# A change to a kernel

A Trainium2 kernel in raw Bass. Each change is traced through the code before it is run; then its result is given, and at the end why.

## The inputs

From the reference program:

~~~python
D_MODEL = 1024
BATCH = 1
SEQ = 1024
DEPTH = 2
GRID_W = 64
CTX_LEN = 256
EPS = 1e-6
ATTN_QBLOCK = 128
ROPE_BASE = 10000.0
MLA_HEADS = 8
MLA_Q_RANK = 384
MLA_KV_RANK = 256
MLA_NOPE = 64
MLA_ROPE = 32
MLA_V = 64
ROPE_PAIRS = MLA_ROPE // 4
MLSTM_HEADS = 4
MLSTM_DH = 128
MLSTM_CONV = 3
MLSTM_CHUNK = 64
GLA_HEADS = 4
GLA_DK = 64
GLA_DV = 128
GLA_GATE_RANK = 16
GLA_TAU = 16.0
GLA_CHUNK = 64
NA_HEADS = 8
NA_DH = 64
NA_KH = 8
NA_KW = 16
BRANCH_A = MLA_HEADS * MLA_V
BRANCH_B = MLSTM_HEADS * MLSTM_DH
BRANCH_C = GLA_HEADS * GLA_DV
BRANCH_D = NA_HEADS * NA_DH
EVEN_SPLITS = (MLA_Q_RANK, MLA_KV_RANK, MLA_ROPE, BRANCH_B, BRANCH_B, BRANCH_B, BRANCH_B, 4 * MLSTM_HEADS, BRANCH_A + BRANCH_B)
ODD_SPLITS = (GLA_HEADS * GLA_DK, GLA_HEADS * GLA_DK, BRANCH_C, 2 * GLA_GATE_RANK, BRANCH_D, BRANCH_D, BRANCH_D, BRANCH_C + BRANCH_D)
EVEN_IN = sum(EVEN_SPLITS)
ODD_IN = sum(ODD_SPLITS)
DEPTH_2 = 1
N_MEM = 256
MEM_HEADS = 4
MEM_HEAD_DIM = 128
LRU_BLOCK = 64
def setup_inputs(seed=0):
    out = dict(first_inputs(seed))
    for name, value in second_inputs(seed + 1).items():
        if name != "x":
            out[name + "_2"] = value
    return out
def setup_inputs(seed=0):
    import zlib
    import numpy as np
    out = dict(_drawn_inputs(seed))
    spreads = {}
    factors = {'l0_norm': 5.104,
     'l0_b_mod': 2.871,
     'l0_mla_q_norm': 8.0,
     'l0_mla_w_uq': 4.925,
     'l0_mla_kv_norm': 8.0,
     'l0_mlstm_conv_b': 8.0,
     'l0_mlstm_b_i': 8.0,
     'l0_mlstm_norm': 6.343,
     'l1_norm': 3.585,
     'l1_b_mod': 3.457,
     'l1_gla_norm': 7.071,
     'l1_na_rpb': 8.0,
     'g_mix_2': 2.896,
     'b_gate_2': 23.756,
     'conv_b_2': 2.951,
     'b_rg_a_2': 57.2,
     'b_rg_x_2': 54.913,
     'rel_bias_2': 8.0,
     'g_mem_2': 8.0,
     'g_mlp_2': 4.398}
    for name, (base, spread) in spreads.items():
        noise = np.random.default_rng([zlib.crc32(name.encode()), seed]).standard_normal(out[name].shape)
        drawn = base * np.exp(spread * noise) if base else spread * noise
        out[name] = __import__('jax').numpy.asarray(drawn.astype(out[name].dtype))
    for name, factor in factors.items():
        out[name] = (out[name] * factor).astype(out[name].dtype)
    return out
~~~

## The kernel

This version passes the check below. Parts that the changes do not touch are left out, as marked.

~~~python
import math
from contextlib import ExitStack
import numpy as np
import concourse.bass as bass
from concourse import mybir
F32 = mybir.dt.float32
ALU = mybir.AluOpType
ACT = mybir.ActivationFunctionType
AX = mybir.AxisListType.X
P = 128
D = 1024
KD = D // P
NCTX, NLAT = 256, 1024
T = NCTX + NLAT
TT = T // P
# ... lines 16 to 20 left out
class Memory:
    whole, top = None, 0
# ... lines 23 to 33 left out
class Stage:
# ... lines 35 to 41 left out
        Memory.top = self.bottom
        return self.stack.__exit__(*e)
    def sb(self, name, shape, dt=F32):
        words = 1
        for n in shape[1:]:
            words *= n
        a = Memory.whole[0:shape[0], Memory.top:Memory.top + words]
        Memory.top += -(-words // 8) * 8
        assert Memory.top <= WORDS, (self.name, name, Memory.top)
        dims = " ".join(f"d{n}" for n in range(len(shape) - 1))
        return a.rearrange(f"p ({dims}) -> p {dims}", **{f"d{n}": w for n, w in enumerate(shape[1:])})
    def ps(self, name, shape, dt=F32):
        return self.stack.enter_context(self.nc.psum_tensor(f"{self.name}_{name}", shape, dt))
    def sem(self, name):
        self.sems.append(Memory.held.enter_context(self.nc.semaphore(f"{self.name}_{name}")))
        Memory.sems.append(self.sems[-1])
        return self.sems[-1]
    def queue_sem(self, name):
        return Memory.kept.enter_context(self.nc.semaphore(f"{self.name}_{name}"))
    def go_to(self, at):
        assert Memory.top <= at, (Memory.top, at)
        Memory.top = at
# ... lines 64 to 69 left out
        last = nc.tensor.matmul(bank[:, t:t + 1], acc[:, t * P:(t + 1) * P], ones[:, 0:1], start=True, stop=True)
# ... lines 71 to 73 left out
        last = nc.tensor.matmul(bank[:, a * P:(a + 1) * P], rcol[:, t:t + 1].broadcast_to([P, P]), ident[:], start=True, stop=True)
    return last
def thirds():
    return [(0, 512), (512, 512), (1024, 256)]
def halves_of(o, w):
    return [(0, NCTX, 1), (NCTX, w - NCTX, 0)] if o == 0 else [(o, w, 0)]
def modulation(nc, name, io, mod, gain, U, H, rcol, ones, ident, eps, at, h_late, w_first):
    NC = NB = 4
    with Stage(nc, name) as s:
# ... lines 83 to 91 left out
        part = s.sb("part", [P, 2, 512])
# ... lines 93 to 144 left out
        def _(pe):
            def turn(c):
                pe.wait_ge(copied, c + 1)
                for a in range(4):
                    last = nc.tensor.matmul(col[:, 4 * c + a, :], part[:, c % 2, a * P:(a + 1) * P], sel[:], start=True, stop=True)
                last.then_inc(turned, 1)
# ... lines 151 to 171 left out
        def _(dve):
# ... lines 173 to 181 left out
            def copy(c):
                dve.wait_ge(mm_done, c + 1)
                if c >= 2:
                    dve.wait_ge(turned, c - 1)
                nc.vector.tensor_copy(part[:, c % 2, :], acc[:, c % 2, :]).then_inc(copied, 1)
# ... lines 187 to 214 left out
def mlp_block(nc, name, U, H, io, rcol, ones, ident, eps, ahead, ahead_at, last_squares, banks):
# ... lines 216 to 224 left out
    at = {nc_: i for i, nc_ in enumerate(seq)}
    last_of = [max(at[(n, c)] for c in ORDER) for n in range(NS)]
    act_evicts = ("P1", "P5", "P6", "P4")
    by_act, by_dve = {}, {}
# ... lines 229 to 236 left out
    with Stage(nc, name) as s:
# ... lines 238 to 241 left out
        S = s.sb("S", [P, 2, 3, 512])
# ... lines 243 to 298 left out
        def _(pe):
# ... lines 300 to 304 left out
            def product(n, c):
                kind, f, q, h = steps[n]
                o, wd, to = shape_of(n)
# ... lines 308 to 398 left out
        def _(dve):
# ... lines 400 to 449 left out
            def up_square(n, c):
                kind, f, q, h = steps[n]
                row, o = {"P3": (q, 512), "P7": (4 + q, 512), "P2": (q, 0), "P4": (4 + q, 0)}[c]
                to = hid[:, row, o:o + 512]
# ... lines 454 to 470 left out
            def down_event(n, c):
                kind, f, q, h = steps[n]
                o, wd, to = shape_of(n)
# ... lines 474 to 485 left out
            def inverse(h):
                dve.wait_ge(rooted, h + 1)
                nc.vector.reciprocal(rcol[:, 4 * h:4 * h + 4], rcol[:, 4 * h:4 * h + 4]).then_inc(rinvd, 1)
            def finish(h, k):
                if k == 0:
                    dve.wait_ge(spreaded, 2 + h)
                to = acc[:, k, 512 * h:512 * h + 512]
# ... lines 493 to 516 left out
def gemm_tm(nc, name, x, kt, t0, tn, w_dram, n, out_dram):
    with Stage(nc, name) as s:
# ... lines 519 to 540 left out
        def _(act):
            for j in range(tn // P):
# ... lines 543 to 545 left out
                nc.scalar.activation(ev[:, j % 2, :], prod[:, j % 2, 0:n], ACT.Copy).then_inc(free, 1)
# ... lines 547 to 551 left out
    def __init__(self, q, keys, vt, out, bias=None):
        self.q, self.keys, self.vt, self.out, self.bias = q, keys, vt, out, bias
        self.nk = sum(n for _, n in keys)
# ... lines 555 to 558 left out
def mla_stream():
    real = [("t1", 0), ("ckv", 0), ("ckv", 1), ("cq", 0), ("cq", 1), ("cq", 2)] + [("mv", j) for j in range(4)]
    tiles, CH, evc = [], [], [0]
    m = 0
    for ring, ((what, j), (o, w)) in enumerate([(t, c) for c in thirds() for t in real[:2]] + [(t, c) for t in real[2:] for c in thirds()]):
# ... lines 564 to 567 left out
        while m < 32 and ring >= (1 if m < 2 else 3 + 27 * (m // 2) // 16):
            tiles.append(("mod", m))
            CH.append((len(tiles) - 1, "mod", m, 0, 0, None))
            evc.append(evc[-1] + m % 2)
            m += 1
    return tiles, CH, evc
def mla_block(nc, name, U, H, io, v_dram, a_dram, n_dram, f_dram, o_dram, mod, gain, rcol, mod1, ones, ident, eps, ahead, h_late, w_first):
    TILES, CH, evc = mla_stream()
    NT, NCH, NW, NE = len(TILES), len(CH), 7, 2
    end_of = {c[0]: n + 1 for n, c in enumerate(CH)}
    first_of = {c[0]: n for n, c in reversed(list(enumerate(CH)))}
    users = {b: [n for n, c in enumerate(CH) if c[5] == b] for b in range(3)}
    prior = {n: (us[i - 1] if i else None) for us in users.values() for i, n in enumerate(us)}
    mv_chunks = [n for n, c in enumerate(CH) if c[1] == "mv"]
    done_evict = lambda what, j: evc[max(n for n, c in enumerate(CH) if c[1] == what and c[2] == j) + 1]
# ... lines 583 to 599 stand in the diff
    scale = 96 ** -0.5
    with Stage(nc, name) as s:
        area = s.sb("area", [P, 7680 + 5120 + 2560 + 1280 + 6400 + 5120 + 1280])
        def part(o, *dims):
            n = math.prod(dims)
            names = " ".join(f"d{i}" for i in range(len(dims)))
            return area[:, o:o + n].rearrange(f"p ({names}) -> p {names}", **{f"d{i}": d for i, d in enumerate(dims)})
        RING, K, V = 0, 7680, 7680 + 5120
        QS = V + 2560
        LAT = QS + 1280
# ... lines 610 to 616 stand in the diff
        uqw, ukw, uvw = part(WM, 8, 384), part(WM + 3072, 4, 256), part(WM + 4096, 4, 256)
        tab = part(WM + 5120, T)
# ... lines 619 to 631 stand in the diff
        TR, B7 = banks[:, 6], banks[:, 7]
        w_ready = [s.sem(f"w_ready{i}") for i in range(NW)]
        stored = [s.sem(f"stored{i}") for i in range(NE)]
        chunked, evicted = s.sem("chunked"), s.sem("evicted")
        tab_in, zeroed, silued, turned, mod_done = (s.sem(c) for c in ("tab_in", "zeroed", "silued", "turned", "mod_done"))
        misc_in, g_in, g_out, wm_in = (s.queue_sem(c) for c in ("misc_in", "g_in", "g_out", "wm_in"))
        biased, logged, g_max, floored = (s.sem(c) for c in ("biased", "logged", "g_max", "floored"))
# ... lines 639 to 647 stand in the diff
        def _(sp):
# ... lines 649 to 663 left out
            sp.dma_start(tab[0:64, :], io["rope"]).then_inc(tab_in, 16)
            sp.dma_start(tab[64:P, :], io["rope"]).then_inc(tab_in, 16)
# ... lines 666 to 677 left out
            sp.wait_ge(kv_mm, len(KV))
# ... lines 679 to 681 left out
            for g in range(NG):
                j, t = groups[g]
                sp.wait_ge(oev, g + 1)
                sp.dma_start(o_dram[j * P:(j + 1) * P, t * P:(t + 1) * P], stage[:, g % 4, :]).then_inc(o_out[g % 4], 16)
        @block.gpsimd
        def _(pool):
# ... lines 688 to 703 left out
            pool.wait_ge(g_out, 16 * 6)
# ... lines 705 to 710 stand in the diff
                pe.wait_ge(evicted, evc[[n for n, x in enumerate(CH) if x[1] == "mod" and x[2] == 2 * c + 1][0] + 1])
                for a in range(2):
                    last = nc.tensor.matmul(B7[:, 4 * c + 2 * a:4 * c + 2 * a + 2], mpart[:, c % 2, a * P:(a + 1) * P], sel,
                                            start=True, stop=True)
                last.then_inc(turned, 1)
            def mod_tile(n):
                t, _, m, _, _, _ = CH[n]
                c, h = divmod(m, 2)
# ... lines 719 to 752 left out
            def late_sums():
                pe.wait_ge(hadd, 11)
                column_sums(nc, banks[:, 5, 256:512], total, ones, range(4, TT)).then_inc(hsum, 1)
# ... lines 756 to 785 left out
            used = [(mod_done, 1)]
            def take_bank():
                sem, n = used[0]
                pe.wait_ge(sem, n)
            def up_kv(n):
                j, what, o, wd = KV[n]
                if 3 <= n < 6:
                    pe.wait_ge(*((kr_act, 2) if n == 5 else (kr_dve, 1) if n == 4 else (kr_act, 1)))
                elif n >= 6:
                    pe.wait_ge(*((kv_a, kv_act[n - 5]) if n % 2 == 0 else (kv_d, kv_dve[n - 5])))
# ... lines 796 to 803 left out
                last.then_inc(kv_mm, 1)
            def up_q(g):
                j, t = groups[g]
                take_bank()
                for hh in range(2):
                    for kk in range(3):
# ... lines 810 to 877 stand in the diff
                t, what, j, o, wd, bank = CH[n]
                act.wait_ge(chunked, n + 1)
                if what == "mod":
# ... lines 881 to 883 left out
                    nc.scalar.activation(mpart[:, c % 2, :], TR[:, 0:256], ACT.Copy).then_inc(evicted, 1)
# ... lines 885 to 897 left out
                nc.scalar.activation(dst, src, ACT.Copy).then_inc(evicted, 1)
# ... lines 899 to 906 left out
            def root(width, n, m):
# ... lines 908 to 910 left out
                nc.scalar.activation(rinv, SS[:, 0:T], ACT.Sqrt, bias=eps, scale=1.0 / width).then_inc(rooted, 1)
# ... lines 912 to 931 left out
            for n in range(NCH):
                what, j, o = CH[n][1:4]
# ... lines 934 to 940 stand in the diff
                    shift(1)
# ... lines 942 to 948 left out
                if (what, j) == ("cq", 0):
# ... lines 950 to 954 left out
                    nc.scalar.activation(lg, lg, ACT.Ln, bias=1.0).then_inc(logged, 1)
# ... lines 956 to 960 left out
                if (what, j) == ("mv", 0):
                    square(5, 4, 0)
                    act.wait_ge(g_max, 1)
                    nc.scalar.activation(fg, fg, ACT.Exp).then_inc(floored, 1)
# ... lines 965 to 969 left out
            for b in (0, 2):
                o, wd = thirds()[b]
                act.wait_ge(kr_mm, b + 1)
                for hh in range(2):
                    rows = slice(64, P) if hh == 0 else slice(0, 64)
                    for j in range(4):
                        last = nc.scalar.activation(k[rows, j, hh, o:o + wd], banks[rows, b, 0:wd], ACT.Copy)
                last.then_inc(kr_act, 1)
            for n in range(0, len(KV), 2):
                j, what, o, wd = KV[n]
                act.wait_ge(kv_mm, n + 1)
                if what == "k":
                    for hh in range(2):
                        rows = slice(64 * hh, 64 * hh + 64)
                        last = nc.scalar.activation(k[rows, j, hh, o:o + wd], banks[rows, (n + 3) % 6, 0:wd], ACT.Copy)
                else:
# ... lines 986 to 1018 stand in the diff
                dve.wait_ge(g_in, 64)
# ... lines 1020 to 1024 left out
            def scan(dst, d0, d1, op0, op1):
                one = lambda r, a: ones[r, 0:1].broadcast_to([4, a])
                for r, cols, rev in ((slice(0, 4), slice(0, T), False), (slice(32, 36), slice(0, NCTX), True), (slice(32, 36), slice(NCTX, T), True)):
# ... lines 1028 to 1068 left out
            nc.vector.reciprocal(rcol[:, 4:TT], rcol[:, 4:TT]).then_inc(hinv, 1)
# ... lines 1070 to 1076 left out
            dve.wait_ge(tab_in, 32)
            nc.vector.tensor_tensor(t1[0:64, :], t1[0:64, :], tab[0:64, :], ALU.mult).then_inc(roped, 1)
# ... lines 1079 to 1082 left out
            dve.wait_ge(turned, 16)
            for x in range(2):
# ... lines 1085 to 1122 stand in the diff
            dve.wait_ge(kr_mm, b + 1)
            for hh in range(2):
                rows = slice(64, P) if hh == 0 else slice(0, 64)
                for j in range(4):
                    last = nc.vector.tensor_copy(k[rows, j, hh, o:o + wd], banks[rows, b, 0:wd])
            last.then_inc(kr_dve, 1)
            for e in range(NE):
                dve.wait_ge(stored[e], 16 * (len(mv_chunks) // NE))
            for n in range(1, len(KV), 2):
                j, what, o, wd = KV[n]
                dve.wait_ge(kv_mm, n + 1)
                if what == "k":
                    for hh in range(2):
                        rows = slice(64 * hh, 64 * hh + 64)
                        last = nc.vector.tensor_copy(k[rows, j, hh, o:o + wd], banks[rows, (n + 3) % 6, 0:wd])
# ... lines 1138 to 1162 stand in the diff
    head = [("mq", 0), ("mk", 0), ("mo", 0)]
    fills = [[("mq", h), ("mk", h), ("mo", h)] for h in (1, 2, 3)] + [[("z", k) for k in range(3)]]
    tail = [("z", k) for k in range(3, 8)]
    tiles = head + [t for f in fills for t in f] + tail
    CH = []
    for n, (what, j) in enumerate(tiles):
# ... lines 1169 to 1176 left out
def mlstm_block(nc, name, U, H, io, v_dram, a_dram, n_dram, f_dram, o_dram, mod, mod1, gain, rcol, ones, ident, eps, ahead, ahead_at, o_out):
    DH = 128
    scale = DH ** -0.5
# ... lines 1180 to 1189 left out
    by_dve = [c[5] in ADDS for c in CH]
# ... lines 1191 to 1207 left out
    with Stage(nc, name) as s:
# ... lines 1209 to 1251 left out
        scored, kwed, argued, exped, weighed, pv, stated, combed = (
            s.sem(c) for c in ("scored", "kwed", "argued", "exped", "weighed", "pv", "stated", "combed"))
# ... lines 1254 to 1383 left out
        def _(pe):
# ... lines 1385 to 1426 left out
            def score(i):
                h, n = slots[i]
                if n == 0:
                    pe.wait_ge(silued, h + 1)
                if i >= 2:
                    pe.wait_ge(weighed, i - 1)
                    pe.wait_ge(kwed, inner(i - 2))
                B = banks[:, 2 + i % 2]
                for d in range(2):
                    c = slice(orders[d][n] * P, orders[d][n] * P + P)
                    last = nc.tensor.matmul(B[:, d * P:(d + 1) * P], qk[:, h % 2, 1, c], qk[:, h % 2, 0, c], start=True, stop=True)
                    if n < TT - 1:
                        last = nc.tensor.transpose(B[:, (2 + d) * P:(3 + d) * P], qk[:, h % 2, 1, c], ident[:])
                last.then_inc(scored, 1)
            def weigh(i):
# ... lines 1442 to 1452 left out
                for d in range(2):
                    B = banks[:, 4 + 2 * (i % 2) + d]
# ... lines 1455 to 1483 left out
            for q in range(NO // 2):
# ... lines 1485 to 1490 left out
                for c in OUT:
                    B = banks[:, OUT_BANK[c], :]
# ... lines 1493 to 1690 left out
        def _(dve):
            def conv(h, side):
# ... lines 1693 to 1699 left out
                to, xs, cwj = qk[:, h % 2, side, :], x[:, side, :], cw[:, 4 * side + h, :]
# ... lines 1701 to 1743 left out
            def finish(i):
                h, n = slots[i]
                dve.wait_ge(pv, i + 1)
                B = [banks[:, 4 + 2 * (i % 2) + d] for d in range(2)]
# ... lines 1748 to 1778 left out
                for d in range(2):
                    c = orders[d][n]
                    to = hs[:, h, c, :]
# ... lines 1782 to 1860 left out
            def plain(k):
# ... lines 1862 to 1927 left out
            for q in range(NO // 2):
# ... lines 1929 to 1931 left out
                B = banks[:, OUT_BANK["ctx"], :]
# ... lines 1933 to 1955 left out
KEEPS = {"P1": 0, "P5": 1, "P6": 2}
ADDS = {"P2": 0, "P7": 1, "P3": 2}
GIVES = {"P2": (0, 0), "P7": (1, 512), "P3": (0, 512), "P4": (1, 0)}
def l1_chunks():
    out = [(0, "fm", o, w, "ga", 0, None) for o, w in chunks(0, T)]
    tiles = [("gv", j) for j in range(4)] + [("gk", j) for j in range(2)] + [("gq", j) for j in range(2)]
    tiles += [("nk", j) for j in range(4)] + [("nq", j) for j in range(4)] + [("nv", j) for j in range(4)]
# ... lines 1963 to 1971 left out
def gla_layer(nc, name, U, H, io, nq_dram, nk_dram, nv_dram, z_dram, h_dram, osum, mod1, gain, rcol, ident):
# ... lines 1973 to 1984 left out
    NW, NE = 3, 2
    to_dram = [n for n, c in enumerate(CH) if c[4] in ("nk", "nq", "nv", "z") and (c[6] == "ctx" or c[6] in GIVES)]
    ev_of = {n: i for i, n in enumerate(to_dram)}
    by_dve = [c[6] in ADDS for c in CH]
# ... lines 1989 to 2002 left out
    pieces = [(ch, o, w) for ch in range(4) for o, w in chunks(0, T)]
    with Stage(nc, name) as s:
# ... lines 2005 to 2018 left out
        S = s.sb("S", [P, 4, P])
# ... lines 2020 to 2037 left out
        argd, exped, prep, scored, atted, pv, stated = (
# ... lines 2039 to 2047 left out
        def dest(n):
# ... lines 2049 to 2052 left out
            if c == "ctx":
                to = ev[:, ev_of[n] % NE, :] if n in ev_of else None
# ... lines 2055 to 2157 left out
        def evict(act, n):
# ... lines 2159 to 2161 left out
            if CH[n][6] in KEEPS:
                before = [m for m in range(n) if CH[m][6] in ADDS and ADDS[CH[m][6]] == KEEPS[CH[n][6]]]
# ... lines 2164 to 2229 left out
        def _(pe):
# ... lines 2231 to 2251 left out
            def outputs(i):
                ch, n, c = slots[i]
                hp, d = chains[ch]
                OU = GL[:, 2 + i % 2, :]
                pe.wait_ge(atted, i + 1)
                if i >= 2:
                    pe.wait_ge(stated, i - 1)
                if lat[i]:
                    for h in range(2):
                        nc.tensor.matmul(OU[:, h * P:(h + 1) * P], v[:, c, (2 * hp + h) * P:(2 * hp + h + 1) * P],
                                         att[:, i % 2, h, :], start=True, stop=False)
                        nc.tensor.matmul(OU[:, h * P:(h + 1) * P], S[:, ch, :], qz[:, 3 + i % 3, h, :],
                                         start=False, stop=True)
                nc.tensor.matmul(OU[:, 256:512], kdT[:, i % 2, :], v[:, c, hp * 256:(hp + 1) * 256],
                                 start=True, stop=True).then_inc(pv, 1)
            for c, (o, wd) in enumerate(thirds()):
                spread(nc, GL[:, c], rcol, ident, range(o // P, (o + wd) // P)).then_inc(spreaded, 1)
            done = 0
# ... lines 2270 to 2285 left out
        def _(act):
            def soft(p):
                ch, o, n = pieces[p]
                hp, d = chains[ch]
                act.wait_ge(gated, p + 1)
                if p >= 2:
                    act.wait_ge(cum, p - 1)
                nc.scalar.activation(t1[:, p % 2, 0:n], GL[:, p % 4, 0:n], ACT.Abs, bias=bg[:, hp, d:d + 1]).then_inc(absed, 1)
                act.drain()
                nc.scalar.activation(t1[:, p % 2, 0:n], t1[:, p % 2, 0:n], ACT.Exp, scale=-1.0)
                act.drain()
                nc.scalar.activation(t1[:, p % 2, 0:n], t1[:, p % 2, 0:n], ACT.Ln, bias=1.0).then_inc(logged, 1)
# ... lines 2298 to 2498 left out
    one = np.ones((P, 1), np.float32)
# ... lines 2500 to 2516 left out
    tiles = head + [t for f in fills for t in f]
# ... lines 2518 to 2542 left out
    fill, at = [], len(head)
# ... lines 2544 to 2549 left out
def latent_block(nc, name, U, H, io, gates_dram, od_dram, dt_dram, rep_dram, h_dram, y_dram, rcol, ones, ident, eps, ahead, banks, from_na, w_at, squares, last_gate, gf, gx):
# ... lines 2551 to 2555 left out
    NW, NE = 4, 3
    by_dve = [c[4] in ADDS for c in CH]
# ... lines 2558 to 2571 left out
    scale = 64 ** -0.5
# ... lines 2573 to 2588 left out
        mx, nm, sums, rinv = (small[:, i] for i in range(4))
        def part(o, *dims):
            n = math.prod(dims)
            names = " ".join(f"d{i}" for i in range(len(dims)))
            return area[:, o:o + n].rearrange(f"p ({names}) -> p {names}", **{f"d{i}": d for i, d in enumerate(dims)})
# ... lines 2594 to 2597 left out
        bias, bias2 = part(BIAS, 8, 256), part(BIAS + 2048, 4, P)
        sco, pr = part(LATE, 2, 2, 256), part(LATE + 512 * 2, 2, 2, 256)
# ... lines 2600 to 2602 left out
        prT = s.sb("prT", [P, 2, 512])
# ... lines 2604 to 2617 left out
        prod, S, TR, O = banks[:, 0:2], banks[:, 2:4], banks[:, 4:6], banks[:, 6:8]
# ... lines 2619 to 2632 left out
        scored, maxed, exped, normed, trans, copied, pv, oev = (
            s.sem(c) for c in ("scored", "maxed", "exped", "normed", "trans", "copied", "pv", "oev"))
# ... lines 2635 to 2640 left out
        low_sem, cexp, combined = s.sem("low"), s.sem("cexp"), s.sem("combined")
# ... lines 2642 to 2913 left out
            def turn(i):
                nk = keys_of(i)
                if slots[i][0] < 3:
                    pe.wait_ge(exped, i + 1)
                else:
                    pe.wait_ge(normed, i - 47)
                if i >= 2:
                    pe.wait_ge(copied, i - 1)
                for hh in range(2):
                    for t in range(nk):
                        at = (hh * nk + t) * P if slots[i][0] < 3 else t * 256 + hh * P
                        last = nc.tensor.transpose(TR[:, i % 2, at:at + P], pr[:, i % 2, hh, t * P:(t + 1) * P], ident[:])
                last.then_inc(trans, 1)
# ... lines 2927 to 3155 left out
            def soft(i):
                g, j, u = slots[i]
                nk = P * keys_of(i)
                act.wait_ge(maxed, i + 1)
                if i >= 2:
                    act.wait_ge(trans, i - 1)
                for hh in range(2):
                    if g < 3:
                        last = nc.scalar.activation(pr[:, i % 2, hh, 0:nk], sco[:, i % 2, hh, 0:nk], ACT.Exp,
                                                    bias=osb[:, i % 4, hh, 64:65], scale=1.0, accum_out=osb[:, i % 4, hh, 65:66])
                    else:
                        last = nc.scalar.activation(pr[:, i % 2, hh, :], S[:, i % 2, hh * 256:hh * 256 + 256], ACT.Exp,
                                                    bias=nm[:, i % 2, hh:hh + 1], scale=mscale, accum_out=sums[:, i % 2, hh:hh + 1])
                last.then_inc(exped, 1)
# ... lines 3170 to 3383 left out
            def outputs(i):
                g, j, u = slots[i]
                dve.wait_ge(pv, i + 1)
                if g == 3:
                    nc.vector.tensor_copy(oT[:, j, 2 * u * P:2 * u * P + 256], O[:, i % 2, 0:256]).then_inc(oev, 1)
                else:
                    nc.vector.tensor_copy(osb[:, i % 4, :, 0:64], O[:, i % 2, 0:128].rearrange("p (a c) -> p a c", a=2)).then_inc(oev, 1)
# ... lines 3391 to 3540 left out
    nkt = [n // P for n in keys]
# ... lines 3542 to 3546 left out
    on_act = [b < 2 for i, b in batch]
    by_act = [sum(on_act[:n]) for n in range(len(batch) + 1)]
    by_dve = [n - by_act[n] for n in range(len(batch) + 1)]
    NO, GATE0 = 8, 8
    with Stage(nc, name) as s:
        at = Memory.top
# ... lines 3553 to 3560 left out
        mx, nm, sums, inv = (s.sb(c, [P, 4]) for c in ("mx", "nm", "sums", "inv"))
        pr = early[:, 0:3584].rearrange("p (i h t) -> p i h t", i=2, h=2)
        prT = early[:, 3584:7168].rearrange("p (i t q) -> p i t q", i=2, q=P)
# ... lines 3564 to 3578 left out
        S = [banks[:, 2 * h:2 * h + 2].rearrange("p b t -> p (b t)") for h in range(2)]
# ... lines 3580 to 3587 left out
        scored, biased, maxed, exped, trans, cp_act, cp_dve, inverted, pv, oev = (
            s.sem(c) for c in ("scored", "biased", "maxed", "exped", "trans", "cp_act", "cp_dve", "inverted", "pv", "oev"))
# ... lines 3590 to 3716 left out
            def turn(i, which):
                for b in which:
                    m = first_b[i] + b
                    tiles = [(x // nkt[i], x % nkt[i]) for x in range(4 * b, min(4 * b + 4, 2 * nkt[i]))]
                    pe.wait_ge(exped, 2 * i + tiles[-1][0] + 1)
                    if m >= 2:
                        pe.wait_ge(*((cp_act, by_act[m - 1]) if on_act[m - 2] else (cp_dve, by_dve[m - 1])))
                    for a, (h, t) in enumerate(tiles):
                        last = nc.tensor.transpose(banks[:, 4 + m % 2, a * P:(a + 1) * P], pr[:, i % 2, h, t * P:(t + 1) * P], ident[:])
                    last.then_inc(trans, 1)
# ... lines 3727 to 3822 left out
            def soft(i):
                for h in range(2):
                    act.wait_ge(maxed, 2 * i + h + 1)
                    c = 2 * (i % 2) + h
                    if i >= 2 and h == 0:
                        act.wait_ge(inverted, i - 1)
                    nc.scalar.activation(pr[:, i % 2, h, 0:keys[i]], pr[:, i % 2, h, 0:keys[i]], ACT.Exp, bias=nm[:, c:c + 1], scale=1.0,
                                         accum_out=sums[:, c:c + 1]).then_inc(exped, 1)
            def copy(i):
                for b in range(nb[i]):
                    m = first_b[i] + b
                    if not on_act[m]:
                        continue
                    act.wait_ge(trans, m + 1)
                    if i >= 2:
                        act.wait_ge(pv, i - 1)
                    n = min(4, 2 * nkt[i] - 4 * b)
                    nc.scalar.activation(prT[:, i % 2, 4 * b:4 * b + n, :], banks[:, 4 + m % 2, 0:n * P].rearrange("p (a c) -> p a c", c=P),
                                         ACT.Copy).then_inc(cp_act, 1)
# ... lines 3842 to 3913 left out
            def copy(i):
                for b in range(nb[i]):
                    m = first_b[i] + b
                    if on_act[m]:
                        continue
                    dve.wait_ge(trans, m + 1)
                    if i >= 2:
                        dve.wait_ge(pv, i - 1)
                    n = min(4, 2 * nkt[i] - 4 * b)
                    nc.vector.tensor_copy(prT[:, i % 2, 4 * b:4 * b + n, :],
                                          banks[:, 4 + m % 2, 0:n * P].rearrange("p (a c) -> p a c", c=P)).then_inc(cp_dve, 1)
# ... lines 3925 to 3930 left out
            def outputs(i):
                p, u = slots[i]
                dve.wait_ge(pv, i + 1)
                uu = NA_UNITS[u][0]
                to, B = zn[:, p, uu * P:(uu + 1) * P], banks[:, 6 + i % 2]
                nc.vector.tensor_tensor(to, B[:, P:2 * P], to, ALU.mult)
                if 0 <= i - GATE0 < 16:
                    j, o = divmod(2 * (i - GATE0), 8)
                    dve.wait_ge(ygla, j + 1)
                    x = osum[:, j, o * P:(o + 2) * P]
                    nc.vector.scalar_tensor_tensor(out=x, in0=x, scalar=gl[:, j:j + 1], in1=B[:, 2 * P:4 * P], op0=ALU.mult, op1=ALU.mult)
                dve.drain()
                nc.vector.tensor_tensor(to, B[:, 0:P], to, ALU.mult).then_inc(oev, 1)
# ... lines 3944 to 4039 left out
    Memory.held, Memory.kept, Memory.sems, Memory.top = ExitStack(), ExitStack(), [], 0
# ... lines 4041 to 4045 left out
        ones, ident, eps = s.sb("ones", [P, P]), s.sb("ident", [P, P]), s.sb("eps", [P, 1])
# ... lines 4047 to 4062 left out
def tile_fm(w, mult=2):
# ... lines 4064 to 4075 left out
    w0 = np.clip(c - 8, 0, 48)
# ... lines 4077 to 4096 left out
    inv = (1.0 / (np.float32(10000.0) ** (np.arange(8, dtype=np.float32) / np.float32(8)))).astype(np.float32)
# ... lines 4098 to 4184 left out
~~~

## The check

Each version is built for the chip and then run in the instruction-level simulator with its race detector on. The run must end, and the outputs must be finite and agree with the reference within bounds. A version can fail by a data race, a semaphore race, a deadlock, NaN or inf, wrong values, a read of memory that it has not written, or a refusal by the build. The simulator fills memory that was never written with NaN and refuses most reads of bytes that still belong to an earlier tile.

## Change 1, to the kernel above

~~~diff
--- before.py
+++ after.py
@@ -583,17 +583,7 @@
     groups = [(j, t) for j in range(4) for t in list(range(2, TT)) + [0, 1]]
     NG = len(groups)
     nkt = [TT if t >= 2 else 2 for _, t in groups]
-    batches = {}
-    order = []
-    for g in range(NG):
-        for hh in range(2):
-            batches[2 * g + hh] = []
-            for b0 in range(0, nkt[g], 4):
-                batches[2 * g + hh].append(len(order))
-                order.append((2 * g + hh, b0, min(4, nkt[g] - b0)))
-    on_act = [b0 == 4 for u, b0, n in order]
-    by_act = [sum(on_act[:n]) for n in range(len(order) + 1)]
-    by_dve = [n - by_act[n] for n in range(len(order) + 1)]
+    adds = [4 if nkt[g] == TT else 1 for g in range(NG) for hh in range(2)]
     KV = [(j, what, o, wd) for j in range(4) for what in ("k", "v") for o, wd in thirds()]
     kv_act = [(n + 1) // 2 for n in range(len(KV) + 1)]
     kv_dve = [n // 2 for n in range(len(KV) + 1)]
@@ -610,7 +600,7 @@
         WM = LAT + 6400
         k = H[:].rearrange("p (j h) t -> p j h t", h=2)
         w = part(RING, NW, D)
-        prT, pr = part(RING, 2, 2, TT, P), part(RING + 5120, 2, T)
+        pr, part_sum = part(RING, 4, T), part(RING + 5120, 4, 5 * P)
         v = part(K, 4, TT, P)
         q, stage = part(QS, 3, 2, P), part(QS + 768, 4, P)
         lat = part(LAT, 5, T)
@@ -619,13 +609,14 @@
         sq, rinv = part(K, 2, T), part(K + 2560, T)
         t1, ev = part(V, T), part(V + T, NE, 512)
         total, hs = part(K, T), part(K + 1280, 2, 512)
+        top, low = part(V, 2, P), part(V + 2 * P, 2, P)
         late = [(512, 512, 4 + i) for i in range(4)] + [(1024, 256, i) for i in range(8)]
         krsel = part(V + T + 1024, P)
         mpart, sc, cc, sel, b1 = (part(QS + o, *d) for o, d in ((0, (2, 256)), (512, (KD, 32)), (768, (16,)), (784, (2,)), (792, (24,))))
         b36, b0 = part(QS + 816, 2), part(QS + 820, KD)
         ig, fg, lg, cs = (part(WM + 1280 * i, T)[0:36] for i in range(4))
         gq, gk = s.sb("gq", [P, 3]), s.sb("gk", [P, 2])
-        mx, nm, sums, inv = s.sb("mx", [P, 4]), s.sb("nm", [P, 4]), s.sb("sums", [P, 2, 2]), s.sb("inv", [P, 2, 2])
+        mx = s.sb("mx", [P, 2, 2])
         banks = s.ps("banks", [P, 8, 512])
         SS = banks[:, 3:6].rearrange("p b t -> p (b t)")
         S = [banks[:, 3 * a:3 * a + 3].rearrange("p b t -> p (b t)") for a in range(2)]
@@ -639,9 +630,10 @@
         squared, summed, rooted, scaled, roped, kr_mm = (s.sem(c) for c in ("squared", "summed", "rooted", "scaled", "roped", "kr_mm"))
         spreaded, lifted, normed = s.sem("spreaded"), s.sem("lifted"), s.sem("normed")
         hsq, hadd, hsum, hroot, hinv = (s.sem(c) for c in ("hsq", "hadd", "hsum", "hroot", "hinv"))
-        kr_act, kr_dve, kv_mm, kv_a, kv_d, q_mm, q_ev = (s.sem(c) for c in ("kr_act", "kr_dve", "kv_mm", "kv_act", "kv_dve", "q_mm", "q_ev"))
-        scored, maxed, exped, trans, cp_dve, cp_act, inverted, pv, oev = (
-            s.sem(c) for c in ("scored", "maxed", "exped", "trans", "cp_dve", "cp_act", "inverted", "pv", "oev"))
+        kr_act, kr_dve, kv_mm, kv_a, kv_d = (s.sem(c) for c in ("kr_act", "kr_dve", "kv_mm", "kv_act", "kv_dve"))
+        q_mm, q_raw, q_ev = (s.sem(c) for c in ("q_mm", "q_raw", "q_ev"))
+        scored, topped, top_tr, maxed, max_mm, max_row, lowered, exped, partial, pv, oev = (
+            s.sem(c) for c in ("scored", "topped", "top_tr", "maxed", "max_mm", "max_row", "lowered", "exped", "partial", "pv", "oev"))
         o_out = [s.sem(f"o_out{i}") for i in range(4)]
         block = s.block()
         @block.sync
@@ -705,6 +697,40 @@
             pool.dma_start(ukw, io["l0_w_uk"].rearrange("(j p) c -> p j c", p=P)).then_inc(wm_in, 16)
             pool.dma_start(uvw, io["l0_w_uv"].rearrange("(j p) c -> p j c", p=P)).then_inc(wm_in, 16)
             pool.dma_start(uqw, io["l0_w_uq"].rearrange("(j p) c -> p j c", p=P)).then_inc(wm_in, 16)
+            def turn_q(g):
+                j, t = groups[g]
+                pool.wait_ge(q_raw, g + 1)
+                if g >= 3:
+                    pool.wait_ge(partial, sum(adds[:2 * g - 4]))
+                for hh in range(2):
+                    if g or hh:
+                        pool.wait_ge(q_ev, 2 * g + hh)
+                    rope = slice(64, P) if hh == 0 else slice(0, 64)
+                    nc.gpsimd.tensor_tensor(q[rope, g % 3, hh, :], q[rope, g % 3, hh, :], tab[rope, t * P:(t + 1) * P],
+                                            ALU.mult).then_inc(q_ev, 1)
+            def key_sums(u):
+                g, hh = divmod(u, 2)
+                done = sum(adds[:u])
+                e, to = pr[:, u % 4, :], part_sum[:, u % 4, :]
+                pool.wait_ge(exped, u + 1)
+                pool.wait_ge(q_ev, min(2 * g + 6, 2 * NG))
+                if u >= 4:
+                    pool.wait_ge(pv, g - 1)
+                if nkt[g] == 2:
+                    nc.gpsimd.tensor_tensor(to[:, 0:P], e[:, 0:P], e[:, P:2 * P], ALU.add).then_inc(partial, 1)
+                    return
+                nc.gpsimd.tensor_tensor(to, e[:, 0:5 * P], e[:, 5 * P:10 * P], ALU.add).then_inc(partial, 1)
+                for n, (w0, o) in enumerate(((2 * P, 2 * P), (P, P), (P, 4 * P))):
+                    pool.wait_ge(partial, done + n + 1)
+                    nc.gpsimd.tensor_tensor(to[:, 0:w0], to[:, 0:w0], to[:, o:o + w0], ALU.add).then_inc(partial, 1)
+            pool.wait_ge(tab_in, 32)
+            turn_q(0)
+            turn_q(1)
+            for g in range(NG):
+                if g + 2 < NG:
+                    turn_q(g + 2)
+                key_sums(2 * g)
+                key_sums(2 * g + 1)
         @block.tensor
         def _(pe):
             def turn_mod(c):
@@ -810,68 +836,71 @@
                         last = nc.tensor.matmul(B7[:, 256 + hh * P:256 + (hh + 1) * P], uqw[:, 2 * j + hh, kk * P:(kk + 1) * P],
                                                 lat[:, 2 + kk, t * P:(t + 1) * P], start=kk == 0, stop=kk == 2)
                 last.then_inc(q_mm, 1)
-                used[0] = (q_ev, g + 1)
-            def score(u, o, wd):
+                used[0] = (q_raw, g + 1)
+            def score(u):
                 g, hh = divmod(u, 2)
                 j, t = groups[g]
-                if o == 0:
-                    pe.wait_ge(q_ev, g + 1)
-                    if u >= 2:
-                        pe.wait_ge(exped, u - 1)
-                    else:
-                        pe.wait_ge(kv_a, kv_act[len(KV)])
-                        pe.wait_ge(kv_d, kv_dve[len(KV)])
-                last = nc.tensor.matmul(S[hh][:, o:o + wd], q[:, g % 3, hh, :], k[:, j, hh, o:o + wd], start=True, stop=True)
-                if o + wd == nkt[g] * P:
-                    last.then_inc(scored, 1)
-            def turn(m):
-                u, b0, n = order[m]
-                if b0 == 0:
-                    pe.wait_ge(exped, u + 1)
-                if m >= 1:
-                    pe.wait_ge(*((cp_act, by_act[m]) if on_act[m - 1] else (cp_dve, by_dve[m])))
-                for a in range(n):
-                    last = nc.tensor.transpose(TR[:, a * P:(a + 1) * P], pr[:, u % 2, (b0 + a) * P:(b0 + a + 1) * P], ident[:])
-                last.then_inc(trans, 1)
-            def weigh(g):
+                pe.wait_ge(q_ev, 2 * g + 2)
+                if u >= 2:
+                    pe.wait_ge(lowered, u - 1)
+                else:
+                    pe.wait_ge(kv_a, kv_act[len(KV)])
+                    pe.wait_ge(kv_d, kv_dve[len(KV)])
+                for kt in range(nkt[g]):
+                    last = nc.tensor.matmul(S[hh][:, kt * P:(kt + 1) * P], k[:, j, hh, kt * P:(kt + 1) * P], q[:, g % 3, hh, :],
+                                            start=True, stop=True)
+                last.then_inc(scored, 1)
+            def turn_top(u):
+                pe.wait_ge(topped, u + 1)
+                nc.tensor.transpose(TR[:, (u % 2) * P:(u % 2 + 1) * P], top[:, u % 2, :], ident[:]).then_inc(top_tr, 1)
+            def spread_max(g):
+                pe.wait_ge(maxed, g + 1)
+                for hh in range(2):
+                    last = nc.tensor.matmul(TR[:, (2 + hh) * P:(3 + hh) * P], mx[:, g % 2, hh:hh + 1].broadcast_to([P, P]), ident[:],
+                                            start=True, stop=True)
+                last.then_inc(max_mm, 1)
+            def weigh(g, tiles):
                 j, t = groups[g]
-                m = batches[2 * g + 1][-1] + 1
-                take_bank()
-                pe.wait_ge(cp_dve, by_dve[m])
-                pe.wait_ge(cp_act, by_act[m])
-                for kt in range(nkt[g]):
+                if tiles[0] == 0:
+                    take_bank()
+                    pe.wait_ge(exped, 2 * g + 2)
+                for kt in tiles:
                     for hh in range(2):
-                        nc.tensor.matmul(B7[64 * hh:64 * hh + 64, 0:P], v[:, j, kt, 64 * hh:64 * hh + 64], prT[:, g % 2, hh, kt, :],
-                                         start=kt == 0, stop=kt == nkt[g] - 1)
-                pe.wait_ge(inverted, g + 1)
+                        nc.tensor.matmul(B7[64 * hh:64 * hh + 64, 0:P], v[:, j, kt, 64 * hh:64 * hh + 64],
+                                         pr[:, (2 * g + hh) % 4, kt * P:(kt + 1) * P], start=kt == 0, stop=kt == nkt[g] - 1)
+            def total_up(g):
+                pe.wait_ge(partial, sum(adds[:2 * g + 2]))
                 for hh in range(2):
-                    last = nc.tensor.matmul(B7[64 * hh:64 * hh + 64, P:2 * P], inv[:, g % 2, hh:hh + 1].broadcast_to([P, 64]), ident[:],
+                    last = nc.tensor.matmul(B7[64 * hh:64 * hh + 64, P:2 * P], ones[:, 0:64], part_sum[:, (2 * g + hh) % 4, 0:P],
                                             start=True, stop=True)
                 last.then_inc(pv, 1)
                 used[0] = (oev, g + 1)
-            def pieces(g):
-                return thirds() if nkt[g] == TT else [(0, 256)]
             pe.wait_ge(wm_in, 48)
             pe.wait_ge(scaled, 2)
             for n in range(len(KV)):
                 up_kv(n)
             up_q(0)
             up_q(1)
-            for hh in range(2):
-                for o, wd in pieces(0):
-                    score(hh, o, wd)
-            for g in range(NG):
-                for hh in range(2):
-                    left = [] if g + 1 == NG else list(pieces(g + 1))
-                    for m in batches[2 * g + hh]:
-                        turn(m)
-                        if left:
-                            score(2 * g + 2 + hh, *left.pop(0))
-                    for o, wd in left:
-                        score(2 * g + 2 + hh, o, wd)
-                    if hh == 0 and g + 2 < NG:
-                        up_q(g + 2)
-                weigh(g)
+            score(0)
+            score(1)
+            for g in range(NG + 1):
+                before = range(nkt[g - 1]) if g else ()
+                if g < NG:
+                    turn_top(2 * g)
+                if g + 2 < NG:
+                    up_q(g + 2)
+                if g < NG:
+                    turn_top(2 * g + 1)
+                if g:
+                    weigh(g - 1, before[:len(before) // 2])
+                if g < NG:
+                    spread_max(g)
+                if g:
+                    weigh(g - 1, before[len(before) // 2:])
+                    total_up(g - 1)
+                if g + 1 < NG:
+                    score(2 * g + 2)
+                    score(2 * g + 3)
         @block.scalar
         def _(act):
             def evict(n):
@@ -934,7 +963,7 @@
                 if what != "mod" or j % 2:
                     evict(n)
                 if n == 1:
-                    nc.scalar.activation(mx[:, 0:1], eps, ACT.Sqrt)
+                    nc.scalar.activation(mx[:, 0, 0:1], eps, ACT.Sqrt)
                     act.wait_ge(hsum, 1)
                     nc.scalar.activation(rcol[:, 4:TT], banks[:, 5, 260:256 + TT], ACT.Sqrt, bias=eps, scale=1.0 / D).then_inc(hroot, 1)
                 if n == 3:
@@ -986,33 +1015,26 @@
                     last = nc.scalar.activation(v[:, j, o // P:(o + wd) // P, :],
                                                 banks[:, (n + 3) % 6, 0:wd].rearrange("p (a c) -> p a c", c=P), ACT.Copy)
                 last.then_inc(kv_a, 1)
+            def copy_q(g):
+                act.wait_ge(q_mm, g + 1)
+                if g >= 3:
+                    act.wait_ge(scored, 2 * (g - 3) + 2)
+                nc.scalar.activation(q[:, g % 3, :, :], B7[:, 256:512].rearrange("p (h t) -> p h t", h=2), ACT.Copy).then_inc(q_raw, 1)
+            def copy_max(g):
+                act.wait_ge(max_mm, g + 1)
+                nc.scalar.activation(low, TR[:, 2 * P:4 * P].rearrange("p (h t) -> p h t", h=2), ACT.Copy).then_inc(max_row, 1)
             def soft(u):
-                g, hh = divmod(u, 2)
-                nk = nkt[g] * P
-                act.wait_ge(maxed, u + 1)
-                if u >= 2:
-                    act.wait_ge(trans, batches[u - 2][-1] + 1)
-                if u >= 4 and hh == 0:
-                    act.wait_ge(inverted, g - 1)
-                nc.scalar.activation(pr[:, hh, 0:nk], S[hh][:, 0:nk], ACT.Exp, bias=nm[:, u % 4:u % 4 + 1], scale=scale,
-                                     accum_out=sums[:, g % 2, hh:hh + 1]).then_inc(exped, 1)
-            def copy(m):
-                u, b0, n = order[m]
-                g, hh = divmod(u, 2)
-                act.wait_ge(trans, m + 1)
-                if g >= 2:
-                    act.wait_ge(pv, g - 1)
-                nc.scalar.activation(prT[:, g % 2, hh, b0:b0 + n, :], TR[:, 0:n * P].rearrange("p (a c) -> p a c", c=P),
-                                     ACT.Copy).then_inc(cp_act, 1)
-            soft(0)
-            soft(1)
+                nk = nkt[u // 2] * P
+                act.wait_ge(lowered, u + 1)
+                nc.scalar.activation(pr[:, u % 4, 0:nk], pr[:, u % 4, 0:nk], ACT.Exp, scale=scale).then_inc(exped, 1)
+            copy_q(0)
+            copy_q(1)
             for g in range(NG):
-                for hh in range(2):
-                    for m in batches[2 * g + hh]:
-                        if on_act[m]:
-                            copy(m)
-                    if g + 1 < NG:
-                        soft(2 * g + 2 + hh)
+                if g + 2 < NG:
+                    copy_q(g + 2)
+                copy_max(g)
+                soft(2 * g)
+                soft(2 * g + 1)
         @block.vector
         def _(dve):
             def gates():
@@ -1085,38 +1107,25 @@
                 nc.vector.tensor_tensor(mod[:, 2 * KD:3 * KD, x], B7[:, 48:64].rearrange("p (a b) -> p a b", b=2)[:, :, x], b0, ALU.add)
                 last = nc.vector.tensor_tensor(mod1[:, :, x], B7[:, 0:48].rearrange("p (a b) -> p a b", b=2)[:, :, x], b1, ALU.add)
             last.then_inc(mod_done, 1)
-            def evict_q(g):
-                j, t = groups[g]
-                dve.wait_ge(q_mm, g + 1)
-                if g >= 3:
-                    dve.wait_ge(scored, 2 * (g - 3) + 2)
-                for hh in range(2):
-                    plain, rope = (slice(0, 64), slice(64, P)) if hh == 0 else (slice(64, P), slice(0, 64))
-                    src = B7[:, 256 + hh * P:256 + (hh + 1) * P]
-                    nc.vector.tensor_copy(q[plain, g % 3, hh, :], src[plain, :])
-                    last = nc.vector.tensor_tensor(q[rope, g % 3, hh, :], src[rope, :], tab[rope, t * P:(t + 1) * P], ALU.mult)
-                last.then_inc(q_ev, 1)
-            def highest(u):
+            def tops(u):
                 g, hh = divmod(u, 2)
                 dve.wait_ge(scored, u + 1)
-                nc.vector.reduce_max(mx[:, u % 4:u % 4 + 1], S[hh][:, 0:nkt[g] * P], AX)
-                dve.drain()
-                if u >= 4:
-                    dve.wait_ge(exped, u - 3)
-                nc.vector.tensor_scalar(nm[:, u % 4:u % 4 + 1], mx[:, u % 4:u % 4 + 1], -scale, None, ALU.mult).then_inc(maxed, 1)
-            def copy(m):
-                u, b0, n = order[m]
+                nc.vector.reduce_max(top[:, hh, :], S[hh][:, 0:nkt[g] * P].rearrange("p (t q) -> p q t", q=P), AX).then_inc(topped, 1)
+            def highest(g):
+                dve.wait_ge(top_tr, 2 * g + 2)
+                nc.vector.reduce_max(mx[:, g % 2, :], TR[:, 0:2 * P].rearrange("p (h t) -> p h t", h=2), AX).then_inc(maxed, 1)
+            def lower(u):
                 g, hh = divmod(u, 2)
-                dve.wait_ge(trans, m + 1)
-                if g >= 2:
-                    dve.wait_ge(pv, g - 1)
-                nc.vector.tensor_copy(prT[:, g % 2, hh, b0:b0 + n, :],
-                                      TR[:, 0:n * P].rearrange("p (a c) -> p a c", c=P)).then_inc(cp_dve, 1)
+                dve.wait_ge(max_row, g + 1)
+                shape = [P, nkt[g], P]
+                nc.vector.tensor_tensor(pr[:, u % 4, 0:nkt[g] * P].rearrange("p (t q) -> p t q", q=P),
+                                        S[hh][:, 0:nkt[g] * P].rearrange("p (t q) -> p t q", q=P),
+                                        low[:, hh, :].rearrange("p (o q) -> p o q", o=1).broadcast_to(shape), ALU.subtract).then_inc(lowered, 1)
             def outputs(g):
                 dve.wait_ge(pv, g + 1)
                 if g >= 4:
                     dve.wait_ge(o_out[g % 4], 16 * (g // 4))
-                nc.vector.tensor_copy(stage[:, g % 4, :], B7[:, P:2 * P])
+                nc.vector.reciprocal(stage[:, g % 4, :], B7[:, P:2 * P])
                 dve.drain()
                 nc.vector.tensor_tensor(stage[:, g % 4, :], B7[:, 0:P], stage[:, g % 4, :], ALU.mult).then_inc(oev, 1)
             b, (o, wd) = 1, thirds()[1]
@@ -1138,25 +1147,15 @@
                 else:
                     last = nc.vector.tensor_copy(v[:, j, o // P:(o + wd) // P, :], banks[:, (n + 3) % 6, 0:wd].rearrange("p (a c) -> p a c", c=P))
                 last.then_inc(kv_d, 1)
-            evict_q(0)
-            evict_q(1)
-            highest(0)
-            highest(1)
             for g in range(NG):
-                for hh in range(2):
-                    for i, m in enumerate(batches[2 * g + hh]):
-                        if not on_act[m]:
-                            copy(m)
-                        if hh == 1 and i == 0 and g + 2 < NG:
-                            evict_q(g + 2)
-                    if g + 1 < NG:
-                        highest(2 * g + 2 + hh)
-                    if hh == 0:
-                        dve.wait_ge(exped, 2 * g + 2)
-                        if g >= 2:
-                            dve.wait_ge(pv, g - 1)
-                        nc.vector.reciprocal(inv[:, g % 2, :], sums[:, g % 2, :]).then_inc(inverted, 1)
-                outputs(g)
+                tops(2 * g)
+                tops(2 * g + 1)
+                highest(g)
+                lower(2 * g)
+                lower(2 * g + 1)
+                if g:
+                    outputs(g - 1)
+            outputs(NG - 1)
         assert NG == 40
         return o_out
 def mlstm_stream():
~~~

### Trace

1. Hunks in order. (a) `batches`, `order`, `on_act` go and `adds` (4 or 1 per unit) comes. (b) `pr` becomes four slots of T at RING, and `part_sum` is four slots of 640 at RING+5120. (c) `top` and `low` go at V. `mx` becomes [P,2,2], and `nm`, `sums`, `inv` go. (d) Semaphores: `q_raw`, `topped`, `top_tr`, `max_mm`, `max_row`, `lowered`, `partial` come; `trans`, `cp_*`, `inverted` go. (e) Pool gains `turn_q` and `key_sums`. (f) PE: `score` is transposed (keys on partitions), with `turn_top`, `spread_max`, split `weigh`, `total_up`. (g) ACT's sqrt warm-up index changes. (h) ACT: `copy_q`, `copy_max`, in-place `soft`. (i) DVE: `tops`, `highest`, `lower`, reciprocal in `outputs`. (j) DVE's loop is rewritten.

2. Space. `pr` takes 4·1280 = 5120 words and `part_sum` 4·640 = 2560, together 7680, which ends exactly at K. `v` takes 5120 from K and ends at V. `top` is V..V+256 and `low` is V+256..V+512, both inside the old `t1`. The named small tiles shrink. The prefetch lines after `sp.wait_ge(kv_mm, len(KV))` are left out, so whether they target V cannot be seen.

3. Old bytes under the new names. `t1` is last needed by the rope product behind `kr_mm`. The first `tops` waits `scored`, which comes later on PE, and matmuls complete in order. `low` is written after `max_mm`, later still. `pr[0]` is written by DVE after `max_row`, so the weight ring is finished. ACT now writes `q`, over `mpart` and `sc`: `copy_q(0)` follows `q_mm`, and `up_q(0)` took `mod_done`, so both PE's and DVE's earlier uses are behind it.

4. Arithmetic. `score` gives out[key, query] per 128-column tile; ten tiles fill 1280 of the 1536 columns in S[hh], and none crosses a bank. Each is a lone start/stop group, so clearing bits harms nothing. `tops` reduces over t, leaving [key row, query]. `turn_top` puts queries on partitions, and `highest` reduces [P,2,P] to [P,2]. `spread_max` yields sum over k of mx[k]·ident[k,n] = mx[n] on every partition. `lower` subtracts that and `soft` applies exp with `scale`. The same shift enters numerator and sum, so rounding of it cancels.

5. Key sum, nkt 10. The first add makes tiles 0..4 from pairs. Then 0,1 += 2,3; 0 += 1; 0 += 4: all ten are covered in four adds. With nkt 2, one add suffices. `ones[:, 0:64]` against `part_sum` sums the partitions. `outputs` takes the reciprocal, drains and multiplies. For t = 0,1 the halves of range(2) are [0] and [1], so start and stop fall on kt 0 and 1.

6. Operand rules. `lower` has one PSUM input and one SBUF input, as has the final multiply. Pool touches only q, tab, pr and part_sum, all SBUF. The Trainium skill's PSUM page allows groups in different quadrants of a bank to be open together, which covers the two halves of `weigh`. `total_up` starts only after they stop, and the clear touches bits, not data.

7. Pool hazards. Does each dependent add wait? `partial >= done+n+1` precedes each one. `turn_q` waits `tab_in` 32 (two DMAs of 16), then `q_raw`. ACT writes all 128 rows of q; Pool then scales the rope rows; `score` waits `q_ev` 2g+2, both halves. Reuse of q by `copy_q(3)` waits `scored` 2, which followed `q_ev` 2.

8. pr reuse at a middle trip, u = 20 (g = 10), slot 0, last used by u = 16. DVE's `outputs(8)` in trip 9 waited pv 9. That comes after PE's `weigh(8)` and its wait on `partial` for units 0..17, so both readers are done. `part_sum` at u = 20 waits pv 9, which is `total_up(8)`. `low` for g = 11 is overwritten only after `soft(21)` waited `lowered` 22. `top` is rewritten after `highest` waited `top_tr`.

9. PSUM banks. S[0] is rewritten by `score(2g+2)` after `lowered` 2g+1, while `lower(2g+1)` reads banks 3..5: disjoint. In bank 6, `highest` waits both transposes, `spread_max` waits `maxed`, and `copy_max` waits `max_mm`. The next `turn_top` needs `tops`, hence `score`, hence `lowered`, hence `max_row`: ACT has left. In bank 7, `up_q(2)` takes `q_raw` 2 and `weigh(0)` takes `q_raw` 4. `up_q(4)` takes `oev` 1, and at g = 38 `weigh(37)` takes `oev` 37. ACT and DVE never read it together.

10. Deadlock, g = 0: PE turn_top(0), up_q(2) on q_raw 2, turn_top(1), spread_max(0), score(2) on q_ev 4 and lowered 1. Pool did turn_q(0) and turn_q(1) first, so q_ev 4 arrives. ACT's `copy_q(2)` then `copy_max(0)` matches PE's order. Middle trip g: `up_q(g+2)` needs `oev` g-1, from DVE trip g-1, needing `total_up(g-2)` in PE trip g-1. That needs Pool's trip g-2, whose `turn_q(g)` was fed by PE and ACT trips g-2. Every arrow points back. Last: g = 40 runs weigh(39), total_up, then outputs(39); `min(2g+6, 2NG)` caps the wait at 80.

11. Semaphore ambiguity. `partial` is raised only by Pool, to 272 in all. `turn_q(g+3)` settles group g before the next group's adds, but for g = 37 and 38 there is no later `turn_q`. Can unit 76's increment stand in for unit 75's last in `total_up(37)`? The skill's TensorE page calls GPSIMD strict FIFO per Q7, and an instruction completes only when all eight cores finish. Each core finishes N before N+1, so the increments land in order. Cross-core stale reads do not arise, as operands stay on their own partitions.

12. Removed waits: `inverted` and `cp_*` guarded inv, sums and prT, which are gone, and `cp_*` also the reuse of TR, bank 6 of step 9; no printed line of this block still names the semaphores. The warm-up write to `mx[:, 0, 0:1]` precedes `highest` by many ordered steps.

13. Weighing. No fault was met. The riskiest access is `lower` overwriting a pr slot that Pool and PE both read; `pe.wait_ge(partial, sum(adds[:2 * g + 2]))` followed by pv in `outputs` closes it. Residual doubt is the unseen prefetch target and the detector's view of Pool's tail increments. The forecast is a pass.

Verdict before the run: it passes the check (chance of passing: 77 in 100).

### Result

The version passed the check. It also gave the right result on a Trainium2 chip.

## Why change 1 passed

A near version failed with a data race:

~~~text
RaceCondition: Serialization hazard (Pool instruction with Q7 core 0 reading SBUF partitions 64-79 then Pool instruction with Q7 core 4 reading SBUF partitions 64-79): the earlier instruction is Pool instruction #32 and engine Pool is only synchronized with Pool instructions through #29 when the current instruction issues; two Q7 cores both reading, or both writing, the same 16 SBUF partitions at the same time can corrupt data and hang the Pool engine (seen on trn2 hardware). Make the Pool engine wait for the earlier instruction's completion before it issues the current one.
Earlier instruction:
[cut]
~~~

From that version to this one:

~~~diff
--- before.py
+++ after.py
@@ -701,5 +701,9 @@
                 j, t = groups[g]
                 pool.wait_ge(q_raw, g + 1)
+                if g >= 3:
+                    pool.wait_ge(partial, sum(adds[:2 * g - 4]))
                 for hh in range(2):
+                    if g or hh:
+                        pool.wait_ge(q_ev, 2 * g + hh)
                     rope = slice(64, P) if hh == 0 else slice(0, 64)
                     nc.gpsimd.tensor_tensor(q[rope, g % 3, hh, :], q[rope, g % 3, hh, :], tab[rope, t * P:(t + 1) * P],
@@ -710,4 +714,5 @@
                 e, to = pr[:, u % 4, :], part_sum[:, u % 4, :]
                 pool.wait_ge(exped, u + 1)
+                pool.wait_ge(q_ev, min(2 * g + 6, 2 * NG))
                 if u >= 4:
                     pool.wait_ge(pv, g - 1)
~~~

The place most easily broken is Pool's order between its own instructions. In a Pool instruction the cores count from the operand's start partition (settled fact). `turn_q` with hh = 0 starts at 64, so core 0 serves 64-79. `key_sums` starts at 0 over 128 partitions, so core 4 serves 64-79. Two cores both reading, or both writing, the same 16 partitions at once is the hazard that the message states.

The near version lacked the waits. Its message has core 0 first and core 4 second on 64-79, which fits `turn_q` hh = 0 followed by a `key_sums` add. It names no source line; likely `turn_q(2)` then `key_sums(0)`. The line against that order is `pool.wait_ge(q_ev, min(2 * g + 6, 2 * NG))`: at g = 0 it needs 6, all halves of groups 0 to 2.

The reverse order is closed by `pool.wait_ge(partial, sum(adds[:2 * g - 4]))`: at g = 3 it needs the adds of units 0 and 1, just issued. `pool.wait_ge(q_ev, 2 * g + hh)` orders successive halves. What each line alone prevents is not run. The `partial` waits inside `key_sums` order the dependent adds.

The trace in hindsight. Steps 7 to 10 carried the pass with sound data-order and deadlock counts, but the riskiest place was missed.

Step 11 gives a false reason, though its conclusion stands, since no printed Pool compute instruction reads bytes that another core wrote; it missed the hazard of two cores on the same partitions at once: "Cross-core stale reads do not arise, as operands stay on their own partitions." With start 64, cores 0-3 serve 64-127, which cores 4-7 serve in `key_sums`; the new waits keep them apart.

Step 13 is false in naming `lower` over `pr` as "the riskiest access"; the near version failed between Pool instructions.

The recounted 272 in step 11 holds: 64·4 + 16·1. Steps 2 and 3 leaned on left-out lines, the prefetch target and the last use of `t1`; the pass settles both doubts for the simulator, and the detector's view of Pool's tail increments too. The chip run gave the right result.

To carry over. When a change adds Pool compute instructions whose operands start at different partitions, map each one's cores from its start partition, and check that Pool waits for completion between any two that put different cores on the same 16 partitions.
